# A change to a kernel

A Trainium2 kernel in raw Bass. Each change is traced through the code before it is run; then its result is given, and at the end why.

## The inputs

From the reference program:

~~~python
D_MODEL = 1024
BATCH = 1
SEQ = 1024
DEPTH = 1
DEC_BATCH = 8
DEC_SEQ = 1
PAST_LEN = 8192
PAGE_SIZE = 128
CONV_DIM = D_MODEL // 2
CONV_W = 3
SGU_DIM = D_MODEL - CONV_DIM
SGU_GROUPS = 4
SGU_GROUP_DIM = SGU_DIM // SGU_GROUPS
CHUNK = 128
IN_DIM = 3 * CONV_DIM + 2 * SGU_DIM
PEER_HEADS = 8
N_KEYS = 128
N_EXPERTS = N_KEYS * N_KEYS
PEER_TOPK = 16
D_QUERY = 256
D_HALF = D_QUERY // 2
TOKEN_BLOCK = 128
EPS = 1e-6
kernel_name = 'hybrid_conv_sgu_peer_decode_step'
_drawn_inputs = setup_inputs
def setup_inputs(seed: int = 0) -> dict:
    key = jax.random.key(seed)
    ks = jax.random.split(key, 24)
    def nrm(k, shape, scale):
        return jax.random.normal(k, shape, jnp.float32) * scale
    return {
        'x_prompt': nrm(ks[0], (BATCH, SEQ, D_MODEL), 1.0),
        'x_sample': nrm(ks[1], (DEC_BATCH, DEC_SEQ, D_MODEL), 1.0),
        'state_conv': nrm(ks[2], (DEPTH, DEC_BATCH, CONV_W - 1, CONV_DIM), 1.0),
        'c_prompt': nrm(ks[3], (BATCH, D_MODEL), 1.0),
        'c_sample': nrm(ks[4], (DEC_BATCH, D_MODEL), 1.0),
        'w_ada': nrm(ks[5], (DEPTH, D_MODEL, 6 * D_MODEL), 0.5 * D_MODEL ** -0.5),
        'b_ada': nrm(ks[6], (DEPTH, 6 * D_MODEL), 0.01),
        'g_pre_mix': 1.0 + nrm(ks[7], (DEPTH, D_MODEL), 0.05),
        'w_in': nrm(ks[8], (DEPTH, D_MODEL, IN_DIM), D_MODEL ** -0.5),
        'conv_w': nrm(ks[9], (DEPTH, CONV_DIM, CONV_W), CONV_W ** -0.5),
        'sgu_norm_g': 1.0 + nrm(ks[10], (DEPTH, SGU_DIM), 0.05),
        'w_s': nrm(ks[11], (DEPTH, SGU_GROUPS, CHUNK, CHUNK), CHUNK ** -0.5),
        'b_s': 1.0 + nrm(ks[12], (DEPTH, SGU_GROUPS, CHUNK), 0.1),
        'w_out': nrm(ks[13], (DEPTH, D_MODEL, D_MODEL), D_MODEL ** -0.5),
        'g_post_mix': 1.0 + nrm(ks[14], (DEPTH, D_MODEL), 0.05),
        'g_pre_ffn': 1.0 + nrm(ks[15], (DEPTH, D_MODEL), 0.05),
        'w_q': nrm(ks[16], (DEPTH, D_MODEL, PEER_HEADS * D_QUERY), D_MODEL ** -0.5),
        'sub_keys': nrm(ks[17], (DEPTH, PEER_HEADS, 2, N_KEYS, D_HALF), D_HALF ** -0.5),
        'expert_u': nrm(ks[18], (DEPTH, N_EXPERTS, D_MODEL), D_MODEL ** -0.5),
        'expert_v': nrm(ks[19], (DEPTH, N_EXPERTS, D_MODEL), D_MODEL ** -0.5),
        'g_post_ffn': 1.0 + nrm(ks[20], (DEPTH, D_MODEL), 0.05),
    }
def setup_inputs(seed=0):
    import zlib
    import numpy as np
    out = dict(_drawn_inputs(seed))
    spreads = {}
    factors = {'g_post_ffn': 4.083}
    for name, (base, spread) in spreads.items():
        noise = np.random.default_rng([zlib.crc32(name.encode()), seed]).standard_normal(out[name].shape)
        drawn = base * np.exp(spread * noise) if base else spread * noise
        out[name] = __import__('jax').numpy.asarray(drawn.astype(out[name].dtype))
    for name, factor in factors.items():
        out[name] = (out[name] * factor).astype(out[name].dtype)
    return out
~~~

## The kernel

This version passes the check below. Parts that the changes do not touch are left out, as marked.

~~~python
import numpy as np
from contextlib import ExitStack
import concourse.bass as bass
from concourse import mybir
F32 = mybir.dt.float32
BF16 = mybir.dt.bfloat16
U32 = mybir.dt.uint32
ALU = mybir.AluOpType
ACT = mybir.ActivationFunctionType
AX = mybir.AxisListType.X
ds = bass.ds
P = 128
D = 1024
KD = D // P
SEQ = 1024
NS = 8
CONV = 512
CB = CONV // P
G = 4
IN_DIM = 3 * CONV + 2 * CONV
HEADS = 8
KEYS = 128
TOPK = 16
# ... lines 24 to 26 left out
NBLK = SEQ // P + 1
EPS = 1e-6
LOWEST = -3.0e38
SHIFT1, SCALE1, GATE1, SHIFT2, SCALE2, GATE2 = range(6)
class Steps:
    def __init__(self, eng, sem, base=0):
        self.eng, self.sem, self.base, self.n = eng, sem, base, 0
# ... lines 34 to 39 left out
def build(nc, t):
    scratch = {
        "mod": nc.dram_tensor("mod_rows", (9, 6, D), F32, kind="Internal").ap(),
        "x1": nc.dram_tensor("x1_rows", (NBLK * P, D), F32, kind="Internal").ap(),
        "h2": nc.dram_tensor("h2_rows", (NBLK * P, D), F32, kind="Internal").ap(),
    }
    with ExitStack() as ctx:
        ident = ctx.enter_context(nc.sbuf_tensor("ident", [P, P], F32))
        keysT = ctx.enter_context(nc.sbuf_tensor("keysT", [P, HEADS * 2, KEYS], F32))
        wide = ctx.enter_context(nc.sbuf_tensor("wide", [P, KD * IN_DIM], F32))
# ... lines 50 to 62 stand in the diff
    QUADS = 4
    Q = P // QUADS
    PER = D // HALF
    with ExitStack() as ctx:
        def sb(name, shape, dt=F32):
# ... lines 68 to 74 stand in the diff
        ada_w = [sb(f"ada_w{r}", [P, KD, HALF]) for r in range(RING)]
        ada_b = sb("ada_b", [P, CHUNKS, P])
        mod = sb("mod", [P, CHUNKS, P])
# ... lines 78 to 85 left out
        h2 = h
        before = sb("s_before", [P, 2, P])
        conv_w = sb("s_conv_w", [P, P, 3])
# ... lines 89 to 91 left out
        v_gain = sb("s_v_gain", [P, P])
# ... lines 93 to 99 left out
        ps_T = ctx.enter_context(nc.psum_tensor("ps_T", [P, HALF], F32))
        ps_wsT = ctx.enter_context(nc.psum_tensor("ps_wsT", [P, G, P], F32))
        ps_ada = [ctx.enter_context(nc.psum_tensor(f"ps_ada{r}", [P, P], F32)) for r in range(RING)]
        ps_p = ctx.enter_context(nc.psum_tensor("s_ps_p", [P, D], F32))
        ps_o = ctx.enter_context(nc.psum_tensor("s_ps_o", [P, PER, P], F32))
# ... lines 105 to 110 left out
        def sample_rows(ap, j):
            return ap[SEQ:SEQ + NS, :].rearrange("r (n j c) -> r n j c", j=QUADS, c=P)[:, :, j, :]
# ... lines 113 to 150 left out
        def _(sp):
            sp.dma_start(c_rows[0:NS, :], t["c_sample"]).then_inc(c_landed, 16)
            sp.dma_start(c_rows[NS:ROWS, :], t["c_prompt"]).then_inc(c_landed, 16)
# ... lines 154 to 159 left out
            sp.dma_start(w_in[:, :, :], t["w_in"][0].rearrange("(k p) n -> p k n", p=P)).then_inc(win_landed, 16)
            sp.dma_start(w_out[:, :, :], t["w_out"][0].rearrange("(k p) n -> p k n", p=P)).then_inc(wout_landed, 16)
            sp.wait_ge(const_done, CONSTS)
            sp.dma_start(scratch["h2"][SEQ:SEQ + P, :].rearrange("p (a c) -> p a c", c=P),
                         zero[:, :].rearrange("p (a c) -> p a c", a=1).to_broadcast([P, KD, P])).then_inc(zero_stored, 16)
# ... lines 165 to 180 left out
            for j in range(QUADS):
                sp.dma_start(sample_rows(scratch["x1"], j), x1[Q * j:Q * j + NS, :, :]).then_inc(stored, 16)
            sp.wait_ge(zero_stored, 16)
            sp.wait_ge(row_step, SAMPLE_H2)
            for j in range(QUADS):
                sp.dma_start(sample_rows(scratch["h2"], j), h2[Q * j:Q * j + NS, :, :]).then_inc(stored, 16)
# ... lines 187 to 189 left out
        def _(act):
# ... lines 191 to 194 left out
            nc.scalar.activation(c_act[0:ROWS, :], c_rows[0:ROWS, :], ACT.Silu).then_inc(silu_done, 1)
# ... lines 196 to 200 left out
            for j in range(QUADS):
# ... lines 202 to 207 left out
                act.dma_start(v_gain[all_rows, :], t["sgu_norm_g"][0:1, cols].to_broadcast([Q, P])).then_inc(loaded, 16)
                act.dma_start(w00[all_rows, :], t["w_s"][0:1, j, 0, 0:1].to_broadcast([Q, 1])).then_inc(loaded, 16)
                act.dma_start(b0[all_rows, :], t["b_s"][0:1, j, 0:1].to_broadcast([Q, 1])).then_inc(loaded, 16)
# ... lines 211 to 224 left out
            nc.scalar.activation(c_sb[:, :], ps_c, ACT.Copy).then_inc(c_copied, 1)
# ... lines 226 to 234 left out
        def _(pool):
            pool.memset(ident[:, :], 0.0).then_inc(const_done, 1)
# ... lines 237 to 320 left out
        def _(dve):
# ... lines 322 to 342 left out
            dve.tensor_tensor(row(GATE1), row(GATE1), gains[:, 1, :, :], ALU.mult).then_inc(mod_step, 1)
# ... lines 344 to 351 left out
            do(dve.scalar_tensor_tensor(out=h[:, :, :], in0=x[:, :, :], scalar=stat[:, 0, 2:3], in1=row(SCALE1),
                                        op0=ALU.mult, op1=ALU.mult))
            do(dve.tensor_tensor(h[:, :, :], h[:, :, :], row(SHIFT1), ALU.add))
            assert own.n == SAMPLE_H
            dve.wait_ge(ws_turned, 1)
            dve.tensor_copy(wsT[:, :, :], ps_wsT[:, :, :]).then_inc(ws_copied, 1)
            for r in range(4):
                dve.wait_ge(keys_turned, r + 1)
                dve.tensor_copy(keysT[:, 4 * r:4 * r + 4, :].rearrange("p a k -> p (a k)"),
# ... lines 361 to 368 left out
            do(dve.tensor_tensor(y[:, 0, :], before[:, 0, :], conv_w[:, :, 0], ALU.mult))
            do(dve.tensor_tensor(c_sb[:, :], before[:, 1, :], conv_w[:, :, 1], ALU.mult))
            do(dve.tensor_tensor(y[:, 0, :], y[:, 0, :], c_sb[:, :], ALU.add))
            do(dve.tensor_tensor(c_sb[:, :], z[:, :], conv_w[:, :, 2], ALU.mult))
# ... lines 373 to 381 left out
            do(dve.scalar_tensor_tensor(out=v_dev[:, :], in0=v_dev[:, :], scalar=gstat[:, 4:5], in1=v_gain[:, :],
# ... lines 383 to 393 left out
            do(dve.scalar_tensor_tensor(out=x1[:, :, :], in0=ps_o[:, :, :], scalar=stat[:, 1, 2:3], in1=row(GATE1),
# ... lines 395 to 398 left out
            do(dve.reciprocal(stat[:, 2, 2:3], stat[:, 2, 1:2]))
            do(dve.scalar_tensor_tensor(out=h2[:, :, :], in0=x1[:, :, :], scalar=stat[:, 2, 2:3], in1=row(SCALE2),
# ... lines 401 to 407 stand in the diff
        def sem(name):
            return ctx.enter_context(nc.semaphore(name))
# ... lines 410 to 415 left out
        gate1_b = sb("gate1_b", [P, D])
        scale2_b = sb("scale2_b", [P, D])
        shift2_b = sb("shift2_b", [P, D])
        scale1_f = sb("scale1_f", [P, KD])
        shift1_f = sb("shift1_f", [P, KD])
        conv_w = sb("conv_w_f", [P, CB, 3])
        rest = sb("rest", [P, 2 * CONV])
        v_dev, v_sq = rest[:, 0:CONV], rest[:, CONV:2 * CONV]
        v_norm = sb("v_norm", [P, CONV])
        v_gain = sb("v_gain", [P, CONV])
        c_sb, y_sb = v_dev, v_sq
        bs_row = sb("bs_row", [1, CONV])
# ... lines 428 to 432 left out
        banks = [ctx.enter_context(nc.psum_tensor(f"mix_bank{i}", [P, HALF], F32)) for i in range(2)]
        pair = [ctx.enter_context(nc.psum_tensor(f"mix_pair{i}", [P, D], F32)) for i in range(3)]
# ... lines 435 to 437 left out
        ps_v = [ps_h, banks[0]]
        ps_b = pair[0][:, 0:HALF]
# ... lines 440 to 445 stand in the diff
        const_done = sem("mconst_done")
        ssq_done = sem("ssq_done")
# ... lines 448 to 476 left out
        h2_stored = sem("h2_stored")
        state_stored = sem("state_stored")
        x1_left, h2_left = sem("x1_left"), sem("h2_left")
# ... lines 480 to 485 stand in the diff
            sp.wait_ge(x1_done, 1 + 4 * h + b + 1)
            sp.dma_start(scratch["x1"][ds(row, P), :], x1w[:, :]).then_inc(x1_stored, 16)
            sp.wait_ge(h2_done, 4 * h + b + 1)
            sp.dma_start(scratch["h2"][ds(row, P), :], h2w[:, :]).then_inc(h2_stored, 16)
            sp.wait_ge(x1_stored, 64 * h + 16 * b + 16)
            sp.sem_inc(x1_left, 1)
            sp.wait_ge(h2_stored, 64 * h + 16 * b + 16)
            sp.sem_inc(h2_left, 1)
        def load_x(sp, h, b, landed):
            sp.dma_start(x_in[b % 2][:, :], x_rows[h * HALF + b * P:h * HALF + (b + 1) * P, :]).then_inc(landed[b % 2], 16)
        @block.sync
# ... lines 497 to 511 stand in the diff
                for b in range(TB):
# ... lines 513 to 515 left out
            for h in range(PASSES):
                for b in range(TB):
                    if 4 * h + b < 2:
                        sp.wait_ge(xn_done, 1 + 4 * PASSES)
                    else:
                        sp.wait_ge(x1_done, 1 + 4 * h + b - 1)
# ... lines 522 to 527 stand in the diff
                            for c in range(CB):
                                sp.dma_start(t["new_conv_prompt"][0, 0, :, c * P:(c + 1) * P].rearrange("k p -> p k"),
                                             z[:, c, 0:2]).then_inc(state_stored, 16)
                store(sp, h, TB - 1)
            sp.wait_ge(state_stored, 16 * CB)
            sp.wait_ge(x1_stored, 16 * 8)
# ... lines 534 to 539 stand in the diff
            pool.wait_ge(u_done, 2 * G)
            pool.dma_start(w_q[:, :, :], t["w_q"][0].rearrange("(k p) n -> p k n", p=P)).then_inc(wq_landed, 16)
            pool.wait_ge(wq_landed, 16)
        @block.scalar
        def _(act):
# ... lines 545 to 551 left out
            def norms(h):
                for b in range(TB + 1):
                    if b < TB:
                        act.wait_ge(x_landed[b % 2], 32 * h + 16 * (b // 2) + 16)
                        act.wait_ge(dve_x, 1 + 4 * h + b)
# ... lines 557 to 563 stand in the diff
                                                        ps_xT[c % 2][k // 4][:, k % 4 * P:(k % 4 + 1) * P],
                                                        ACT.Identity, scale=scale1_f[:, k:k + 1],
                                                        bias=shift1_f[:, k:k + 1])
                        last.then_inc(hT_done, 1)
            norms(0)
            for h in range(PASSES):
                for b in range(TB + 1):
# ... lines 571 to 574 left out
                    if b >= 1:
                        c = b - 1
                        act.wait_ge(mixed_done, 1 + 4 * h + c + 1)
                        nc.scalar.activation(yT[:, CB:KD, c * P:(c + 1) * P],
                                             ps_mixed[:, :].rearrange("p (g n) -> p g n", g=G), ACT.Copy
                                             ).then_inc(mixed_kept, 1)
                for c in range(CB):
# ... lines 582 to 586 left out
                    nc.scalar.activation(c_sb[:, :], ps_c, ACT.Copy).then_inc(c_copied, 1)
                if h + 1 < PASSES:
                    norms(h + 1)
                for b in range(TB):
                    act.wait_ge(o_done, 4 * h + b + 1)
                    act.wait_ge(dve_o, 1 + 8 * h + 2 * b)
                    std(ps_o[b % 2][:, :], D, ossq_done, 4 * PASSES + 8 * h + 2 * b + 1, 1)
                    act.wait_ge(x1_done, 1 + 4 * h + b + 1)
                    std(x1w[:, :], D, x1ssq_done, 4 * PASSES + 8 * h + 2 * b + 2, 2)
        @block.vector
        def _(dve):
# ... lines 598 to 602 left out
            def per_group(n):
                return gstat[:, n, :].rearrange("p (g o) -> p g o", o=1).to_broadcast([P, G, P])
            def norm(h, b):
# ... lines 606 to 610 left out
                dve.wait_ge(dve_x, 1 + 4 * h + b + 1)
                dve.tensor_scalar(rows[b % 2][:, :], x_in[b % 2][:, :], stat[:, 0, 2:3], None, ALU.mult
# ... lines 613 to 619 stand in the diff
                    own = Steps(dve, dve_v, 24 * h + 6 * b)
                    own.did(dve.tensor_reduce(gstat[:, 0, :], groups(ps_v[b % 2]), AX, ALU.add))
# ... lines 622 to 635 left out
                    dve.tensor_tensor(v_norm[:, :], v_dev[:, :], v_gain[:, :], ALU.mult).then_inc(vn_done, 1)
                dve.wait_ge(tail_moved, 1 + h)
                for c in range(CB):
# ... lines 639 to 645 left out
                    own.did(dve.tensor_scalar(y_sb[:, :], z[:, c, 0:HALF], conv_w[:, c, 0:1], None, ALU.mult))
                    for k in (1, 2):
                        own.settle()
                        own.did(dve.scalar_tensor_tensor(out=y_sb[:, :], in0=z[:, c, k:k + HALF],
                                                         scalar=conv_w[:, c, k:k + 1], in1=y_sb[:, :],
# ... lines 651 to 655 left out
                if h + 1 < PASSES:
# ... lines 657 to 663 left out
                if h + 1 < PASSES:
# ... lines 665 to 667 left out
                for b in range(TB):
# ... lines 669 to 673 left out
                    dve.scalar_tensor_tensor(out=x1w[:, :], in0=ps_o[b % 2][:, :], scalar=stat[:, 1, 2:3],
                                             in1=gate1_b[:, :], op0=ALU.mult, op1=ALU.mult).then_inc(o_used, 1)
# ... lines 676 to 682 left out
                    dve.scalar_tensor_tensor(out=h2w[:, :], in0=x1w[:, :], scalar=stat[:, 2, 2:3],
                                             in1=scale2_b[:, :], op0=ALU.mult, op1=ALU.mult).then_inc(h2_scaled, 1)
                    dve.wait_ge(h2_scaled, 4 * h + b + 1)
                    dve.tensor_tensor(h2w[:, :], h2w[:, :], shift2_b[:, :], ALU.add).then_inc(h2_done, 1)
        @block.tensor
        def _(pe):
# ... lines 689 to 704 left out
            def mixed(h, b):
                pe.wait_ge(vn_done, 1 + 4 * h + b + 1)
                pe.wait_ge(mixed_kept, 1 + 4 * h + b)
                for g in range(G):
                    pe.matmul(ps_mixed[:, g * P:(g + 1) * P], v_norm[:, g * P:(g + 1) * P], wsT[:, g, :],
                              start=True, stop=False)
                    last = pe.matmul(ps_mixed[:, g * P:(g + 1) * P], ones_row[:, :],
                                     bs_row[:, g * P:(g + 1) * P], start=False, stop=True)
# ... lines 713 to 715 left out
            for h in range(PASSES):
                for b in range(TB):
# ... lines 718 to 724 left out
                    for k in range(KD):
                        last = pe.matmul(ps_v[b % 2][:, :], hT[:, k, b * P:(b + 1) * P],
                                         w_in[:, k, 3 * CONV + CONV:IN_DIM], start=(k == 0), stop=(k == KD - 1))
# ... lines 728 to 731 left out
                for c in range(CB):
                    if c >= 1:
                        pe.wait_ge(c_copied, 4 * h + c)
                    project(ps_c, CONV + c * P).then_inc(c_done, 1)
# ... lines 736 to 739 left out
                    project(ps_h, 2 * CONV + c * P).then_inc(h_done, 1)
# ... lines 741 to 743 left out
                for g in range(G):
                    if g >= 2:
                        pe.wait_ge(gated_done, 4 * h + g - 1)
                    project(ps_u[g % 2], 3 * CONV + g * P).then_inc(u_done, 1)
                pe.wait_ge(gated_done, 4 * h + 4)
                pe.wait_ge(conv_done, 4 * h + 4)
                if h + 1 < PASSES:
                    turn(h + 1, 0)
                    turn(h + 1, 1)
                for b in range(TB):
                    if b == 1 and h + 1 < PASSES:
# ... lines 755 to 758 left out
                    for n in range(2):
                        for k in range(KD):
# ... lines 761 to 767 stand in the diff
    SEARCHED = 6
    NB = SEQ // P
    WIDE = 2 * TOPK
    TILES = P // 4
    QUADS = TILES // 4
    ROUNDS = 4 * NB
    KEPT = 8
    LAST = TILES * (ROUNDS - 1)
    with ExitStack() as ctx:
        def sb(name, shape, dt=F32):
# ... lines 778 to 784 stand in the diff
        v_rows = [sb(f"v_rows{s}", [P, D]) for s in range(RING)]
        q_sb = sb("q_sb", [P, QCOLS])
# ... lines 787 to 789 left out
        top_v = sb("top_v", [P, 2, TOPK])
        top_i = sb("top_i", [P, 2, TOPK], U32)
        top_f = sb("top_f", [P, 2, TOPK])
        cand = sb("cand", [P, TOPK, TOPK])
        cand_less = sb("cand_less", [P, CAND])
        pair_v = sb("pair_v", [P, TOPK])
        pair_i = sb("pair_i", [P, TOPK], U32)
        pair_hl = sb("pair_hl", [P, 2, TOPK], U32)
        pair_f = sb("pair_f", [P, 2, TOPK])
        pick = sb("pick", [P, 2, TOPK, TOPK])
        pick_f = sb("pick_f", [P, 2, TOPK])
        count_i = sb("count_i", [P, TOPK], mybir.dt.int32)
        count = sb("count", [P, TOPK])
        expert_f = [sb(f"expert_f{i}", [P, 4, WIDE]) for i in range(2)]
        best = sb("best", [P, 2, TOPK])
        gate = [sb(f"gate{i}", [P, 2, TOPK]) for i in range(KEPT + 1)]
        gate_four = [sb(f"gate_four{i}", [P, 4, WIDE]) for i in range(2)]
        total = sb("total", [P, 2])
        inverse = sb("inverse", [P, 2])
        u_idx = [sb(f"u_idx{i}", [P, WIDE], U32) for i in range(KEPT)]
        v_idx = [sb(f"v_idx{i}", [P, TILES], U32) for i in range(KEPT)]
        s_idx = sb("s_idx", [P, 4, 2], U32)
        gateT = sb("gateT", [P, 4, 2])
        dot = sb("dot", [P, 2, WIDE])
        act_u = sb("act_u", [P, WIDE])
        weight = sb("weight", [P, 4, WIDE])
# ... lines 816 to 830 left out
        ps_x = ctx.enter_context(nc.psum_tensor("ps_x", [P, D], F32))
        ps_y = ctx.enter_context(nc.psum_tensor("ps_y", [P, D], F32))
        ps_a = ctx.enter_context(nc.psum_tensor("ps_a", [P, 4, P], F32))
        ps_b = ctx.enter_context(nc.psum_tensor("ps_b2", [P, 4, P], F32))
        ps_w = ctx.enter_context(nc.psum_tensor("ps_w", [P, 4, P], F32))
        ps_t = ctx.enter_context(nc.psum_tensor("ps_t", [P, 4, P], F32))
# ... lines 837 to 844 left out
        def found_in(n):
            if n < 0:
# ... lines 847 to 852 stand in the diff
            j = g - LAST
            if j < 0:
                return v_rows[g % RING], v_landed[g % RING], g // RING + 1
            if j % (2 * RING) < RING:
# ... lines 857 to 863 stand in the diff
        u_landed = [sem(f"u_landed{s}") for s in range(RING)]
        v_landed = [sem(f"v_landed{s}") for s in range(RING)]
# ... lines 866 to 877 left out
        head_step = sem("head_step")
        lowered = sem("lowered")
# ... lines 880 to 885 stand in the diff
        gate_four_done = sem("gate_four_done")
        sample_dots = sem("sample_dots")
# ... lines 888 to 893 left out
        weight_done = sem("weight_done")
        weight_turned = sem("weight_turned")
# ... lines 896 to 904 left out
        block = ctx.enter_context(nc.Block())
        @block.sync
        def _(sp):
            def load_x1(b):
                if b < NB:
                    sp.dma_start(x1_in[:, :], scratch["x1"][b * P:(b + 1) * P, :]).then_inc(x1_landed, 16)
                else:
                    sp.dma_start(x1_in[0:NS, :], scratch["x1"][SEQ:SEQ + NS, :]).then_inc(x1_landed, 16)
            def rows_of(b):
                sp.wait_ge(out_done, b + 1)
# ... lines 915 to 921 stand in the diff
                if b + 1 < NB:
                    sp.wait_ge(h2_turned, 2 * b + 2)
                    sp.wait_ge(x_kept, b + 1)
                    sp.dma_start(h2_in[:, :], scratch["h2"][(b + 1) * P:(b + 2) * P, :]).then_inc(h2_landed, 16)
# ... lines 926 to 928 left out
            for m in range(2):
                for a in range(4):
                    row = SEQ + 4 * m + a
                    sp.dma_start(w_q[32 * a:32 * a + 32, m, 0:D], scratch["h2"][row:row + 1, :].to_broadcast([32, D])
# ... lines 933 to 936 left out
            sp.dma_start(t["y_sample"][:, 0, :], out_rows[0:NS, :]).then_inc(out_stored, 16)
# ... lines 938 to 942 left out
        def _(pool):
            pool.memset(eps[:, :], EPS).then_inc(const_done, 1)
            pool.iota(count_i[:, :], pattern=[[1, TOPK]], base=0, channel_multiplier=0).then_inc(const_done, 1)
# ... lines 946 to 961 left out
                pool.indirect_dma_start(home[:, :], None, t["expert_v"][0],
                                        bass.IndirectOffsetOnAxis(ap=idx, axis=0)).then_inc(landed, 16)
# ... lines 964 to 970 stand in the diff
                        if i == 0:
                            pool.wait_ge(s_idx_ready, 4)
                        gather_u(WIDE * n + i, s_idx[:, i // 2, i % 2:i % 2 + 1])
                    if n >= 1:
# ... lines 975 to 979 left out
                        gather_v(g if n < ROUNDS or i < TILES // 2 else g + NS, v_idx[(n - 1) % KEPT][:, m:m + 1])
                        if n == ROUNDS and i == TILES // 2 - 1:
                            for e in range(NS):
                                gather_v(g + 1 + e, s_idx[:, e // 2, e % 2:e % 2 + 1])
        @block.scalar
        def _(act):
            act.dma_start(gate2_b[:, :], scratch["mod"][NS:NS + 1, GATE2, :].to_broadcast([P, D])).then_inc(gains_landed, 16)
            act.wait_ge(const_done, 6)
            act.dma_start(gate2_s[0:NS, :], scratch["mod"][0:NS, GATE2, :]).then_inc(gains_landed, 16)
            act.dma_start(gain2[:, :], t["g_post_ffn"][0:1, :].to_broadcast([P, D])).then_inc(gains_landed, 16)
            def turn(blk):
                for n, ps in enumerate((ps_a, ps_b)):
                    act.wait_ge(h2_turned, 2 * blk + n + 1)
                    nc.scalar.activation(h2T[:, 4 * n:4 * n + 4, :], ps[:, :, :], ACT.Copy).then_inc(h2T_done, 1)
            def keep_x(blk):
                act.wait_ge(h2_landed, 16 * blk + 16)
                if blk:
                    act.wait_ge(dots_done, WIDE * 4 * blk)
                nc.scalar.activation(ps_x[:, :], h2_in[:, :], ACT.Copy).then_inc(x_kept, 1)
            def keep_head(hd):
                if hd % HEADS == 0 and hd:
                    turn(hd // HEADS)
                act.wait_ge(q_done, hd + 1)
                nc.scalar.activation(q_sb[:, :], flat_a[:, 0:QCOLS], ACT.Copy).then_inc(q_copied, 1)
                act.wait_ge(qT_done, hd + 1)
                nc.scalar.activation(qT_sb[:, :], flat_b[:, 0:QCOLS], ACT.Copy).then_inc(qT_copied, 1)
                act.wait_ge(s_done, hd + 1)
                if hd:
                    act.wait_ge(head_step, CHAIN * (hd - 1) + SEARCHED)
                nc.scalar.activation(s_sb[:, :, :].rearrange("p a b -> p (a b)"), flat_a[:, 0:QCOLS], ACT.Copy
                                     ).then_inc(s_copied, 1)
            def picked(n):
                if n < ROUNDS:
# ... lines 1013 to 1019 stand in the diff
            def keep_picked(n):
                act.wait_ge(picked_turned, n + 1)
                if KEPT <= n < ROUNDS:
                    act.wait_ge(v_used, QUADS * (n - KEPT + 1))
                for a in range(4):
                    rows = slice(32 * a, 32 * a + 32)
                    dst = v_idx[n % KEPT][rows, :] if n < ROUNDS else s_idx[rows, n - ROUNDS, :]
                    tiles = TILES if n < ROUNDS else 2
                    last = nc.scalar.activation(dst, ps_expert[rows, a:a + 4 * (tiles - 1) + 1:4], ACT.Copy)
                    if n >= ROUNDS:
                        last = nc.scalar.activation(gateT[rows, n - ROUNDS, :], ps_gate[rows, a:a + 5:4], ACT.Copy)
                last.then_inc(v_idx_ready if n < ROUNDS else s_idx_ready, 1)
            def gelu(n):
                act.wait_ge(dots_done, WIDE * (n + 1))
# ... lines 1034 to 1036 left out
            def keep_weight(n):
# ... lines 1038 to 1040 left out
                for a in range(4):
                    src = ps_weight[32 * a:32 * a + 32, a:P:4].rearrange("p (j r) -> p j r", j=4)
                    last = nc.scalar.activation(diagonal(spread[n % 2], 4, QUADS, a), src, ACT.Copy)
                last.then_inc(spread_done, 1)
            def normalise(ps, b, rows):
# ... lines 1046 to 1048 left out
                nc.scalar.activation(out_rows[rows, :], ps[rows, :], ACT.Copy).then_inc(y_kept, 1)
# ... lines 1050 to 1054 left out
                                     ).then_inc(y_std, 1)
            keep_x(0)
# ... lines 1057 to 1062 stand in the diff
                    gelu(n - 1)
                for found in found_in(n - 1):
                    exponentials(found)
                if n % 4 == 0 and 4 <= n < ROUNDS:
                    keep_x(n // 4)
                if n % 4 == 1 and n >= 5:
                    normalise(ps_y, n // 4 - 1, slice(0, P))
                if n >= 1:
                    keep_weight(n - 1)
                for found in found_in(n - 1):
                    keep_picked(found)
# ... lines 1074 to 1082 stand in the diff
            for a in range(4):
                last = nc.scalar.activation(diagonal(spread_s, 4, 2, a), weight_s[32 * a:32 * a + 32, :, :], ACT.Copy)
            last.then_inc(sample_spread, 1)
            normalise(ps_x, NB - 1, slice(0, NS))
            normalise(ps_y, NB, slice(0, P))
        @block.vector
        def _(dve):
            dve.wait_ge(gains_landed, 16 * 3)
            dve.tensor_tensor(gate2_b[:, :], gate2_b[:, :], gain2[:, :], ALU.mult).then_inc(gate2_done, 1)
            dve.tensor_tensor(gate2_s[0:NS, :], gate2_s[0:NS, :], gain2[0:NS, :], ALU.mult).then_inc(gate2_done, 1)
# ... lines 1093 to 1095 left out
            def retrieve(hd):
                h, n = hd % 2, hd // 2
                own = Steps(dve, head_step, CHAIN * hd)
                dve.wait_ge(s_copied, hd + 1)
                if h == 0 and n >= 2:
                    dve.wait_ge(picked_turned, n - 1)
                    dve.wait_ge(u_idx_ready, min(n - 1, ROUNDS))
# ... lines 1103 to 1116 left out
                own.did(dve.tensor_tensor(
                    cand[:, :, :], top_v[:, 0, :].rearrange("p (a o) -> p a o", o=1).to_broadcast([P, TOPK, TOPK]),
                    top_v[:, 1:2, :].to_broadcast([P, TOPK, TOPK]), ALU.add))
# ... lines 1120 to 1153 left out
                own.did(dve.scalar_tensor_tensor(out=expert_f[n % 2][:, :, h * TOPK:(h + 1) * TOPK],
                                                 in0=pick_f[:, 0:1, :].to_broadcast([P, 4, TOPK]), scalar=float(KEYS),
                                                 in1=pick_f[:, 1:2, :].to_broadcast([P, 4, TOPK]),
                                                 op0=ALU.mult, op1=ALU.add))
                own.settle()
                assert own.n == CHAIN, own.n
            def lower(n):
                dve.tensor_tensor(gate[n % (KEPT + 1)][:, :, :], best[:, :, :], best[:, :, 0:1].to_broadcast([P, 2, TOPK]),
                                  ALU.subtract).then_inc(lowered, 1)
                dve.wait_ge(lowered, n + 1)
            def soften(n):
                own = Steps(dve, soft_step, 3 * n)
                kept = gate[n % (KEPT + 1)][:, :, :]
# ... lines 1167 to 1171 left out
                own.did(dve.tensor_tensor(kept, kept, inverse[:, :].rearrange("p (h o) -> p h o", o=1).to_broadcast(
                    [P, 2, TOPK]), ALU.mult))
                own.settle()
                if n >= ROUNDS:
                    dve.wait_ge(picked_turned, n - 1)
                    flat = kept.rearrange("p h k -> p (h k)").rearrange("p (o k) -> p o k", o=1)
                    dve.tensor_copy(gate_four[n % 2][:, :, :], flat.to_broadcast([P, 4, WIDE])).then_inc(gate_four_done, 1)
# ... lines 1179 to 1182 left out
            def weigh(n):
# ... lines 1184 to 1186 left out
                flat = gate[n % (KEPT + 1)][:, :, :].rearrange("p h k -> p (h k)").rearrange("p (o k) -> p o k", o=1)
                dve.tensor_tensor(weight[:, :, :],
                                  act_u[:, :].rearrange("p (o k) -> p o k", o=1).to_broadcast([P, 4, WIDE]),
                                  flat.to_broadcast([P, 4, WIDE]), ALU.mult).then_inc(weight_done, 1)
# ... lines 1191 to 1199 left out
            def search(hd):
                retrieve(hd)
                if hd % 2:
                    lower(hd // 2)
            search(0)
            search(1)
            for n in range(ROUNDS):
                if n % 4 == 0:
# ... lines 1208 to 1213 stand in the diff
                        emit(n // 4 - 1, slice(0, P), gate2_b)
                    if k == 2:
                        for found in found_in(n - 1):
                            soften(found)
                    if k in places:
                        search(heads[places.index(k)])
                weigh(n)
            dve.wait_ge(xs_landed, 16 * NS)
            for e in range(NS):
                product(WIDE * ROUNDS + e, w_q[:, e % 2, 0:D], dot_s[:, e // 2, e % 2:e % 2 + 1], sample_dots)
# ... lines 1224 to 1226 left out
            emit(NB - 1, slice(0, NS), gate2_s)
            emit(NB, slice(0, P), gate2_b)
        @block.tensor
        def _(pe):
            def turn(blk):
                rows = h2_in if blk < NB else h2_s
                pe.wait_ge(*((h2_landed, 16 * blk + 16) if blk < NB else (hs_landed, 16)))
                for n, ps in enumerate((ps_a, ps_b)):
                    if blk:
                        pe.wait_ge(s_copied if n == 0 else qT_copied, HEADS * blk)
                    for k in range(4):
                        last = pe.transpose(ps[:, k, :], rows[:, (4 * n + k) * P:(4 * n + k + 1) * P], ident[:, :])
                    last.then_inc(h2_turned, 1)
            def queries(hd):
                blk, h = hd // HEADS, hd % HEADS
# ... lines 1242 to 1244 left out
                if hd:
                    pe.wait_ge(s_copied, hd)
                for k in range(KD):
                    last = pe.matmul(flat_a[:, 0:QCOLS], h2T[:, k, :], w_q[:, k, h * QCOLS:(h + 1) * QCOLS],
                                     start=(k == 0), stop=(k == KD - 1))
                last.then_inc(q_done, 1)
            def turn_queries(hd):
                pe.wait_ge(q_copied, hd + 1)
                for p in range(2):
                    last = pe.transpose(flat_b[:, p * P:(p + 1) * P], q_sb[:, p * P:(p + 1) * P], ident[:, :])
                last.then_inc(qT_done, 1)
            def scores(hd):
                h = hd % HEADS
                pe.wait_ge(qT_copied, hd + 1)
                for p in range(2):
                    last = pe.matmul(flat_a[:, p * P:(p + 1) * P], qT_sb[:, p * P:(p + 1) * P], keysT[:, 2 * h + p, :],
                                     start=True, stop=True)
                last.then_inc(s_done, 1)
            def turn_picked(n):
                pe.wait_ge(head_step, CHAIN * 2 * (n + 1))
# ... lines 1265 to 1359 left out
~~~

## The check

Each version is built for the chip and then run in the instruction-level simulator with its race detector on. The run must end, and the outputs must be finite and agree with the reference within bounds. A version can fail by a data race, a semaphore race, a deadlock, NaN or inf, wrong values, a read of memory that it has not written, or a refusal by the build. The simulator fills memory that was never written with NaN and refuses most reads of bytes that still belong to an earlier tile.

## Change 1, to the kernel above

~~~diff
--- before.py
+++ after.py
@@ -50,13 +50,15 @@
         w_in = wide[:, :].rearrange("p (k n) -> p k n", k=KD)
         w_q = wide[:, 0:KD * HEADS * QCOLS].rearrange("p (k n) -> p k n", k=KD)
         spare = [wide[:, a:a + D] for a in range(KD * HEADS * QCOLS, KD * IN_DIM, D)]
+        h2_in = ctx.enter_context(nc.sbuf_tensor("h2_in", [P, D], F32))
+        h2_landed = ctx.enter_context(nc.semaphore("h2_landed"))
         with ExitStack() as weights:
             w_out = weights.enter_context(nc.sbuf_tensor("w_out", [P, KD, D], F32))
             wsT = weights.enter_context(nc.sbuf_tensor("wsT", [P, G, P], F32))
-            condition(nc, t, scratch, ident, w_in, w_out, wsT, keysT)
-            mix_prompt(nc, t, scratch, ident, w_in, w_out, wsT, w_q)
-        peer(nc, t, scratch, ident, w_q, spare, keysT)
-def condition(nc, t, scratch, ident, w_in, w_out, wsT, keysT):
+            condition(nc, t, scratch, ident, w_in, w_out, wsT, keysT, h2_in)
+            mix_prompt(nc, t, scratch, ident, w_in, w_out, wsT, w_q, h2_in, h2_landed)
+        peer(nc, t, scratch, ident, w_q, spare, keysT, h2_in, h2_landed)
+def condition(nc, t, scratch, ident, w_in, w_out, wsT, keysT, c_rows):
     ROWS = NS + 1
     CHUNKS = 6 * D // HALF
     RING = 3
@@ -68,7 +70,6 @@
             return ctx.enter_context(nc.sbuf_tensor(name, shape, dt))
         def sem(name):
             return ctx.enter_context(nc.semaphore(name))
-        c_rows = sb("c_rows", [P, D])
         c_act = sb("c_act", [P, D])
         key_rows = [c_rows, c_act]
         cT = sb("cT", [P, KD, Q])
@@ -401,7 +402,7 @@
                                         op0=ALU.mult, op1=ALU.mult))
             do(dve.tensor_tensor(h2[:, :, :], h2[:, :, :], row(SHIFT2), ALU.add))
             assert own.n == SAMPLE_H2
-def mix_prompt(nc, t, scratch, ident, w_in, w_out, wsT, w_q):
+def mix_prompt(nc, t, scratch, ident, w_in, w_out, wsT, w_q, h2_in, h2_landed):
     with ExitStack() as ctx:
         def sb(name, shape, dt=F32):
             return ctx.enter_context(nc.sbuf_tensor(name, shape, dt))
@@ -440,6 +441,7 @@
         ps_u = [pair[1][:, 0:HALF], pair[1][:, HALF:D]]
         ps_o = [pair[0], pair[2]]
         wq_landed = sem("wq_landed")
+        feature_landed = sem("feature_landed")
         mods_landed = sem("mods_landed")
         x_landed = [sem(f"x_landed{i}") for i in range(2)]
         xr_landed = [sem(f"xr_landed{i}") for i in range(2)]
@@ -480,6 +482,7 @@
         act_own = sem("act_own")
         block = ctx.enter_context(nc.Block())
         x_rows = t["x_prompt"][0]
+        mod = scratch["mod"]
         PASSES = SEQ // HALF
         def store(sp, h, b):
             row = h * HALF + b * P
@@ -497,15 +500,9 @@
         def _(sp):
             load_x(sp, 0, 0, x_landed)
             load_x(sp, 0, 1, x_landed)
-            mod = scratch["mod"]
             with nc.allow_non_contiguous_dma("feature-major vectors"):
-                sp.dma_start(scale1_f[:, :], mod[NS, SCALE1, :].rearrange("(k p) -> p k", p=P)).then_inc(mods_landed, 16)
-                sp.dma_start(shift1_f[:, :], mod[NS, SHIFT1, :].rearrange("(k p) -> p k", p=P)).then_inc(mods_landed, 16)
-                sp.dma_start(conv_w[:, :, :], t["conv_w"][0].rearrange("(c p) k -> p c k", p=P)).then_inc(mods_landed, 16)
-            for dst, n in ((gate1_b, GATE1), (scale2_b, SCALE2), (shift2_b, SHIFT2)):
-                sp.dma_start(dst[:, :], mod[NS:NS + 1, n, :].to_broadcast([P, D])).then_inc(mods_landed, 16)
-            sp.dma_start(v_gain[:, :], t["sgu_norm_g"][0:1, :].to_broadcast([P, CONV])).then_inc(mods_landed, 16)
-            sp.dma_start(bs_row[:, :], t["b_s"].rearrange("a g t -> a (g t)")).then_inc(mods_landed, 16)
+                sp.dma_start(scale1_f[:, :], mod[NS, SCALE1, :].rearrange("(k p) -> p k", p=P)).then_inc(feature_landed, 16)
+                sp.dma_start(shift1_f[:, :], mod[NS, SHIFT1, :].rearrange("(k p) -> p k", p=P)).then_inc(feature_landed, 16)
             for primed in (x1_left, h2_left):
                 sp.sem_inc(primed, 1)
             for h in range(PASSES):
@@ -522,6 +519,9 @@
                     load_x(sp, h, b, xr_landed)
                     if b >= 1:
                         store(sp, h, b - 1)
+                    if h == PASSES - 1 and b == 0:
+                        sp.wait_ge(h2_stored, 16)
+                        sp.dma_start(h2_in[:, :], scratch["h2"][0:P, :]).then_inc(h2_landed, 16)
                     if h == PASSES - 1 and b == 2:
                         sp.wait_ge(tail_moved, 1 + PASSES)
                         with nc.allow_non_contiguous_dma("conv state, feature-major"):
@@ -534,6 +534,11 @@
             sp.wait_ge(h2_stored, 16 * 8)
         @block.gpsimd
         def _(pool):
+            pool.dma_start(v_gain[:, :], t["sgu_norm_g"][0:1, :].to_broadcast([P, CONV])).then_inc(mods_landed, 16)
+            pool.dma_start(bs_row[:, :], t["b_s"].rearrange("a g t -> a (g t)")).then_inc(mods_landed, 16)
+            pool.dma_start(conv_w[:, :, :], t["conv_w"][0].rearrange("(c p) k -> p c k", p=P)).then_inc(mods_landed, 16)
+            for dst, n in ((gate1_b, GATE1), (scale2_b, SCALE2), (shift2_b, SHIFT2)):
+                pool.dma_start(dst[:, :], mod[NS:NS + 1, n, :].to_broadcast([P, D])).then_inc(mods_landed, 16)
             pool.memset(ones_row[:, :], 1.0).then_inc(const_done, 1)
             pool.memset(eps[:, :], EPS).then_inc(const_done, 1)
             pool.memset(z[:, :, 0:2], 0.0).then_inc(const_done, 1)
@@ -557,7 +562,7 @@
                         std(x_in[b % 2][:, :], D, ssq_done, 4 * h + b + 1, 0)
                     if b >= 1:
                         c = b - 1
-                        act.wait_ge(mods_landed, 16 * 8)
+                        act.wait_ge(feature_landed, 16 * 2)
                         act.wait_ge(xT_done, 4 * h + c + 1)
                         for k in range(KD):
                             last = nc.scalar.activation(hT[:, k, c * P:(c + 1) * P],
@@ -613,7 +618,7 @@
                                   ).then_inc(xn_done, 1)
             for b in range(TB):
                 norm(0, b)
-            dve.wait_ge(mods_landed, 16 * 8)
+            dve.wait_ge(mods_landed, 16 * 6)
             for h in range(PASSES):
                 for b in range(TB):
                     dve.wait_ge(v_done, 4 * h + b + 1)
@@ -761,7 +766,7 @@
                             last = pe.matmul(ps_o[b % 2][:, n * HALF:(n + 1) * HALF], yT[:, k, b * P:(b + 1) * P],
                                              w_out[:, k, n * HALF:(n + 1) * HALF], start=(k == 0), stop=(k == KD - 1))
                     last.then_inc(o_done, 1)
-def peer(nc, t, scratch, ident, w_q, spare, keysT):
+def peer(nc, t, scratch, ident, w_q, spare, keysT, h2_in, h2_landed):
     RING = 8
     CAND = TOPK * TOPK
     CHAIN = 28
@@ -778,7 +783,6 @@
             return ctx.enter_context(nc.sbuf_tensor(name, shape, dt))
         def sem(name):
             return ctx.enter_context(nc.semaphore(name))
-        h2_in = sb("h2_in", [P, D])
         h2_s = sb("h2_s", [P, D])
         h2T = sb("h2T", [P, KD, P])
         u_rows = spare + [sb(f"u_rows{s}", [P, D]) for s in range(len(spare), RING)]
@@ -847,6 +851,8 @@
                 return (0,)
             return [hd // 2 for hd in heads_of(n) if hd % 2]
         def heads_of(n):
+            if n < 3:
+                return (range(2, 3), range(3, 6), range(6, 8))[n]
             first = 2 * n + 2 + max(0, n - 20)
             return range(min(first, HEADS * (NB + 1)), min(first + (2 if n < 20 else 3), HEADS * (NB + 1)))
         def v_place(g):
@@ -857,7 +863,6 @@
                 return v_rows[j % RING], v_landed[j % RING], LAST // RING + j // (2 * RING) + 1
             return u_rows[j % RING], u_landed[j % RING], (WIDE * ROUNDS + NS) // RING + j // (2 * RING) + 1
         gains_landed = sem("p_gains_landed")
-        h2_landed = sem("h2_landed")
         hs_landed = sem("hs_landed")
         x1_landed = sem("x1_landed")
         xs_landed = sem("xs_landed")
@@ -880,6 +885,7 @@
         soft_step = sem("soft_step")
         exp_done = sem("exp_done")
         picked_turned = sem("picked_turned")
+        u_half_ready = sem("u_half_ready")
         u_idx_ready = sem("u_idx_ready")
         v_idx_ready = sem("v_idx_ready")
         s_idx_ready = sem("s_idx_ready")
@@ -915,7 +921,6 @@
                 sp.dma_start(t["y_prompt"][0, b * P:(b + 1) * P, :], out_rows[:, :]).then_inc(out_stored, 16)
                 if b + 1 < NB - 1:
                     load_x1(b + 1)
-            sp.dma_start(h2_in[:, :], scratch["h2"][0:P, :]).then_inc(h2_landed, 16)
             load_x1(0)
             sp.dma_start(h2_s[:, :], scratch["h2"][NB * P:(NB + 1) * P, :]).then_inc(hs_landed, 16)
             for b in range(NB):
@@ -964,7 +969,9 @@
             for n in range(ROUNDS + 1):
                 for i in range(WIDE):
                     if n < ROUNDS:
-                        if i == 0:
+                        if n < 2 and i == 0:
+                            pool.wait_ge(u_half_ready, n + 1)
+                        if i == (TOPK if n < 2 else 0):
                             pool.wait_ge(u_idx_ready, n + 1)
                         gather_u(WIDE * n + i, u_idx[n % KEPT][:, i:i + 1])
                     elif i < NS:
@@ -1013,7 +1020,13 @@
                     act.wait_ge(head_step, CHAIN * 2 * (n + 1))
                     if n >= KEPT:
                         act.wait_ge(dots_done, WIDE * (n - KEPT + 1))
-                    nc.scalar.activation(u_idx[n % KEPT][:, :], expert_f[n % 2][:, 0, :], ACT.Copy).then_inc(u_idx_ready, 1)
+                    left = slice(TOPK if n < 2 else 0, WIDE)
+                    nc.scalar.activation(u_idx[n % KEPT][:, left], expert_f[n % 2][:, 0, left], ACT.Copy
+                                         ).then_inc(u_idx_ready, 1)
+            def picked_half(n):
+                act.wait_ge(head_step, CHAIN * (2 * n + 1))
+                nc.scalar.activation(u_idx[n % KEPT][:, 0:TOPK], expert_f[n % 2][:, 0, 0:TOPK], ACT.Copy
+                                     ).then_inc(u_half_ready, 1)
             def exponentials(n):
                 act.wait_ge(lowered, n + 1)
                 nc.scalar.activation(gate[n % (KEPT + 1)][:, :, :], gate[n % (KEPT + 1)][:, :, :], ACT.Exp).then_inc(exp_done, 1)
@@ -1057,6 +1070,7 @@
             turn(0)
             for hd in range(2):
                 keep_head(hd)
+            picked_half(0)
             picked(0)
             for n in range(ROUNDS + 1):
                 if n >= 1:
@@ -1074,9 +1088,14 @@
                 if n < ROUNDS:
                     for hd in heads_of(n):
                         keep_head(hd)
+                        if hd == 3:
+                            picked(1)
                     nc.scalar.activation(warm[:, :], eps[:, :], ACT.Gelu)
+                    if n == 0:
+                        picked_half(1)
                     for found in found_in(n):
-                        picked(found)
+                        if found > 1:
+                            picked(found)
             act.wait_ge(sample_dots, NS)
             nc.scalar.activation(act_s[:, :, :], dot_s[:, :, :], ACT.Gelu).then_inc(sample_gelu, 1)
             act.wait_ge(sample_weight, 1)
@@ -1208,6 +1227,8 @@
                     dve.wait_ge(x_kept, n // 4 + 1)
                 heads = list(heads_of(n))
                 places = (6, 14, 22) if len(heads) == 3 else (10, 19)[:len(heads)]
+                if n == 1:
+                    places = (0, 11, 21)
                 for k in range(WIDE):
                     product(WIDE * n + k, ps_x[:, :], dot[:, n % 2, k:k + 1], dots_done)
                     if n % 4 == 1 and n >= 5 and k == 5:
~~~

### Trace

1. The diff, in its order.
- Outer scope: allocates `h2_in` [128, 1024] F32 and semaphore `h2_landed`, and passes them down.
- `condition`: its own `c_rows` goes; the parameter `c_rows` is now `h2_in`.
- `mix_prompt` setup: adds semaphore `feature_landed` and hoists `mod`.
- SP queue: keeps `scale1_f` and `shift1_f` on `feature_landed`; six other loads leave it.
- SP at `h == PASSES - 1 and b == 0`: loads `h2_in` from `scratch["h2"]` rows 0 to 127.
- Pool queue: gains the six loads on `mods_landed`.
- ACT waits `feature_landed` 32; DVE waits `mods_landed` 96.
- `peer`: drops its own `h2_in`, `h2_landed` and first load.
- `heads_of`: a new table for n = 0, 1, 2.
- `u_half_ready` and `picked_half`: round 0 and 1 expert indices are delivered in halves.
- ACT loop: `picked(1)` moves next to head 3.
- DVE: `places` is (0, 11, 21) in round 1.

2. Space and names. `h2_in` costs 4096 bytes per partition throughout, and `condition` gives back the same 4096 in `c_rows`. `peer` also gives back 4096. Only `mix_prompt` grows, and many of its allocations are left out, so its total cannot be formed. `key_rows = [c_rows, c_act]` still has the same shape.

3. The moved loads. Pool increments: `v_gain`, `bs_row`, `conv_w`, then three broadcasts, 6 × 16 = 96. DVE waits `16 * 6` = 96, the full sum, so partial increments cannot satisfy it. SP gives 2 × 16 = 32 and ACT waits 32 before reading `scale1_f` and `shift1_f`. PE reads `bs_row` in `mixed` after `vn_done >= 1 + 4 * h + b + 1`; that increment comes from DVE after its `mods_landed` wait. Does `conv_w` need the non-contiguous permission that it lost? Its view `(c p) k -> p c k` keeps `k` as a last dim of step 1, unlike `(k p) -> p k`, whose last dim steps 128 elements. The printed view has a contiguous last dim. None of the loads casts or transposes, so the Pool queue may issue them: the Trainium skill's page DMA: Bandwidth & Descriptors reserves only transposes for SP and ACT.

4. The early `h2_in` load. PASSES = 1024 / 512 = 2. Could SP read rows not yet stored? Before h = 1, b = 0, SP ran `store(sp, 0, 3)`, which waits `h2_stored >= 64*0 + 16*3 + 16` = 64. All four stores of pass 0 have landed, so the added wait for 16 is already met, without ambiguity. Later stores write rows 512 and up. In `peer`, the first readers wait for `h2_landed` 16, and the second load waits `h2_turned` 2 and `x_kept` 1, both of which follow the first landing. The semaphore lives in the outer scope, so it survives `mix_prompt`. Closed by those waits.

5. `heads_of` by hand. Before: n = 0 gave 2, 3; n = 1 gave 4, 5; n = 2 gave 6, 7. Now: n = 0 gives {2}; n = 1 gives {3, 4, 5}; n = 2 gives {6, 7}; n = 3 gives `first` = 8, so {8, 9}. No head is lost or repeated. `found_in` changes as a result: `found_in(-1)` = (0,), `found_in(0)` was [1] and is now [], `found_in(1)` was [2] and is now [1, 2], `found_in(2)` = [3]. Every use of `found_in` must survive this shift.

6. Half indices. `picked_half(0)` waits `head_step` 28 and writes columns 0 to 15; `picked(0)` waits 56 and writes 16 to 31. Pool waits `u_half_ready` 1 at i = 0 and `u_idx_ready` 1 at i = 16. For round 1, `picked_half(1)` waits 28 × 3 = 84, which `search(2)` provides at round 0, k = 10. Then `picked(1)` waits 112, from `search(3)` at round 1, k = 0. Can this cycle? The product at round 1, k = 0 needs only a gather from the first half; ACT reaches `keep_head(3)` after `gelu(0)` and `keep_weight(0)`, which depend on round 0. No cycle appears in the printed lines; the PE loop's order is left out.

7. When does round 1's gate become a softmax weight? `lower(1)` runs inside `search(3)`, now at round 1, k = 0, and writes `gate[1]` as `best` less its maximum. The exponential is `exponentials(1)` on ACT, and the normalising is `soften(1)` on DVE.
DVE calls `soften` at `k == 2` `for found in found_in(n - 1)`. In round 1 that is `found_in(0)` = [], so nothing is softened. `soften(1)` comes in round 2, k = 2. But `weigh(1)` stands at the end of round 1 and reads `gate[n % (KEPT + 1)]` with KEPT = 8, that is `gate[1]`. DVE program order therefore puts the use before the normalising.
Before the change `found_in(0)` = [1], so `soften(1)` ran at round 1, k = 2, ahead of `weigh(1)`.

8. Is ACT's exponential at least ordered against that read? ACT iteration n = 1 runs `gelu(0)` and no exponential, since `found_in(0)` is empty. Iteration n = 2 runs `gelu(1)`, then `exponentials(1)`:
`act.wait_ge(lowered, n + 1)`
`nc.scalar.activation(gate[...], gate[...], ACT.Exp)`.
The wait for `lowered` 2 was met at round 1, k = 0. `gelu(1)` waits `dots_done` 64, the last product of round 1. `weigh(1)` needs `act_u` from `gelu(1)`, so its earliest start and the exponential's follow the same GELU. ACT goes straight on to overwrite `gate[1]` in place, all [128, 2, 16] of it, while DVE reads the same bytes in `weigh(1)`.
The exponential's only wait is on `lowered`, which precedes `weigh(1)`; nothing printed makes it wait for `weight_done`. The overview page of the Trainium skill says engines run in parallel and synchronise only through semaphores. The opening lines of `weigh` are left out, but the ACT side has no wait on the read. Only a wait of DVE for `exp_done` there could order the pair the other way, and the printed design gives that job to `soften`.

9. Even if the read won every time, `weigh(1)` would multiply by a lowered score, zero or negative, in place of a softmax weight; if the exponential won, the weight would be unnormalised. The values would be finite but wrong for two heads of the first block's 128 tokens.

10. Other places. Two founds in one round is not new: n = 21 has `first` = 45, heads 45 to 47, founds 22 and 23. Yet there gate 21 was found in round 20, softened at round 21, k = 2, before `weigh(21)`. Round 2: `soften(1)` and `soften(2)` both run at k = 2, ahead of `weigh(2)`, so only round 1 is broken. `retrieve(4)` reuses `expert_f[0]` after `picked_turned` 1 and `u_idx_ready` 1, which cover the PE and ACT readers of round 0.

11. Weighing. The loads, the early `h2_in` and the half indices close. The late softening of round 1 does not: an unordered ACT write of `gate[1]` against the DVE read in `weigh(1)`, with wrong gates on any schedule behind it. With the race detector on, the unordered pair should be met during the run, before the outputs are compared. The forecast is a data race, with wrong values as the alternative.

Verdict before the run: it fails with a data race (chance of passing: 4 in 100).

### Result

The version failed with a data race.

~~~text
RaceCondition: Single-core race (core 0)
READ(gate1) without proper synchronization with prior op WRITE(gate1) which is Activation instruction #231, but this READ is only synchronized with Activation instructions through #230.
Prior Instruction I-10625 : ACT Activation wait:S[lowered]>=2 out=[dt.float32@gate1_set:[[32, 128], [1, 32]]] in=[dt.float32@gate1_set:[[32, 128], [1, 32]], 0, 1, 0] func=ActivationFunctionType.Exp  update:S[exp_done]++1
Current Instruction I-12324 : DVE TensorTensor wait:S[weight_turned]>=1 out=[dt.float32@weight_set:[[128, 128], [1, 128]]] in=[dt.float32@act_u_set:[[32, 128], [0, 4], [1, 32]], dt.float32@gate1_set:[[32, 128], [0, 4], [1, 32]]] op=AluOpType.mult  update:S[weight_done]++1
~~~

## Trying a fix

Steps 7 and 8 found this. Activation #231, the `Exp` that waits `lowered` 2, is `exponentials(1)`; the DVE read of `gate1` is `weigh(1)`, ordered only through #230. Repair: exponentiate after `picked(1)`, then soften in round 1, with neither repeated in round 2.

~~~diff
--- before.py
+++ after.py
@@ -1077,5 +1077,6 @@
                     gelu(n - 1)
                 for found in found_in(n - 1):
-                    exponentials(found)
+                    if found != 1:
+                        exponentials(found)
                 if n % 4 == 0 and 4 <= n < ROUNDS:
                     keep_x(n // 4)
@@ -1091,4 +1092,5 @@
                         if hd == 3:
                             picked(1)
+                            exponentials(1)
                     nc.scalar.activation(warm[:, :], eps[:, :], ACT.Gelu)
                     if n == 0:
@@ -1235,5 +1237,5 @@
                         emit(n // 4 - 1, slice(0, P), gate2_b)
                     if k == 2:
-                        for found in found_in(n - 1):
+                        for found in (n,) if n < 3 else found_in(n - 1):
                             soften(found)
                     if k in places:
~~~

`lower(1)` follows `search(3)` at k = 0 and needs nothing from the moved exponential, so ACT can run it and DVE can soften at k = 2, before `weigh(1)`. Each of founds 0, 1 and 2 is still handled once and in order, so `exp_done` and `soft_step` keep their counts. No space is added. The remaining risk is the left-out PE loop and its use of `found_in`, which a second fault behind this race could expose; a pass is likely. Chance of passing: 84 in 100.

The patched version passed the check.

The run confirms that `gate[1]` is exponentiated and softened before `weigh(1)` reads it, and that the outputs agree with the reference; the patched version was not run on a chip. The patch cures the fault and keeps the new head table and both half deliveries. In round 1 ACT now takes the Exp before `keep_head(4)`, and DVE softens at k = 2. The patch rests on a wait in `soften` that orders it after the exponential; the lines of `soften` that would hold it are left out, so only the clean run bears that wait out. The three hunks were run only together.

## Why change 1 failed

The rule comes from the overview page of the Trainium skill: engines run in parallel and are ordered only by semaphores. Before the change `found_in(0)` was [1], which put both the exponential and `soften(1)` ahead of `weigh(1)`.

A chip would be harmed too: `weigh(1)` uses gates that `soften(1)` has not yet normalised, whichever engine gets there first.

The trace in hindsight. Steps 7 and 8 decided it, and both hold. Step 6 left the PE loop unseen and step 8 the opening of `weigh`; the message shows one wait on that read, `weight_turned` >= 1, which the printed lines do not show. Step 9's wrong values were not run, since the race stopped the version first; softening in round 1 removes their cause as well.

The patched version keeps the Pool loads, the early `h2_in` load and the half indices of both rounds, so the check raised nothing against any of them.

To carry over. When a schedule table moves a producer to a later round, recompute every list derived from it, such as `found_in(n - 1)`, and check that each consumer fixed to a round still comes after its producers.
